# A change to a kernel

A Trainium2 kernel in Tile. Each change is traced through the code before it is run; then its result is given, and at the end why.

## The inputs

From the reference program:

~~~python
D_MODEL = 1024
BATCH = 1
SEQ = 1024
DEPTH = 1
GRID_W = 64
CTX_LEN = 256
N_MIXERS = 2
N_MOD = 6
NORM_EPS = 1e-6
NA_HEADS = 16
NA_HEAD_DIM = D_MODEL // NA_HEADS
NA_WIN_H = 8
NA_WIN_W = 16
HY_FILTER_WIDTH = 64
HY_EMB_DIM = 33
HY_BANDS = (HY_EMB_DIM - 1) // 2
HY_SHORT_WIDTH = 3
HY_DECAY_TARGET = 1e-2
HY_SHORT_DECAY_PCT = 0.3
HY_LONG_DECAY_PCT = 1.5
D_FF = 2816
FFN_CONV_WIDTH = 3
kernel_name = 'hybrid_na_hyena_diffusion_block'
~~~

The reference program's inputs, by name, type and shape:

~~~text
x: float32 [1, 1024, 1024]
c: float32 [1, 1024]
ctx: float32 [1, 256, 1024]
c_ctx: float32 [1024]
l0_w_mod: float32 [1024, 6144]
l0_b_mod: float32 [6144]
l0_norm1: float32 [1024]
l0_norm2: float32 [1024]
l0_na_w_qkv: float32 [1024, 3072]
l0_na_q_gain: float32 [64]
l0_na_k_gain: float32 [64]
l0_na_rpb: float32 [16, 15, 31]
l0_na_w_o: float32 [1024, 1024]
l0_ffn_w_up: float32 [1024, 5632]
l0_ffn_conv_w: float32 [3, 2816]
l0_ffn_conv_b: float32 [2816]
l0_ffn_w_down: float32 [2816, 1024]
l1_w_mod: float32 [1024, 6144]
l1_b_mod: float32 [6144]
l1_norm1: float32 [1024]
l1_norm2: float32 [1024]
l1_hy_w_in: float32 [1024, 3072]
l1_hy_b_in: float32 [3072]
l1_hy_short_w: float32 [3, 3072]
l1_hy_short_b: float32 [3072]
l1_hy_f_w1: float32 [33, 64]
l1_hy_f_b1: float32 [64]
l1_hy_f_w2: float32 [64, 64]
l1_hy_f_b2: float32 [64]
l1_hy_f_w3: float32 [64, 64]
l1_hy_f_b3: float32 [64]
l1_hy_f_wout: float32 [64, 2048]
l1_hy_f_freq: float32 [64]
l1_hy_d_bias: float32 [1024]
l1_hy_w_out: float32 [1024, 1024]
l1_hy_b_out: float32 [1024]
l1_ffn_w_up: float32 [1024, 5632]
l1_ffn_conv_w: float32 [3, 2816]
l1_ffn_conv_b: float32 [2816]
l1_ffn_w_down: float32 [2816, 1024]
~~~

## The kernel

This version passes the check below. Parts that the changes do not touch are left out, as marked.

~~~python
from contextlib import ExitStack
import numpy as np
import concourse.bass as bass
import concourse.tile as tile
from concourse import mybir
from concourse.masks import make_identity
from concourse._compat import with_exitstack
F32 = mybir.dt.float32
F32R = mybir.dt.float32r
AF = mybir.ActivationFunctionType
ALU = mybir.AluOpType
AX = mybir.AxisListType
PSUM = bass.MemoryType.PSUM
DRAM = bass.MemoryType.DRAM
P = 128
D = 1024
KC = D // P
SEQ = 1024
CTX = 256
ROWS, COLS = 16, 64
NB = 8
WH, WW = 8, 16
HEADS = 16
DH = 64
NPAIR = HEADS // 2
DFF = 2816
NF = DFF // P
EPS = 1e-6
SCALE = DH ** -0.5
NT = NB + CTX // P
TORD = [NB, NB + 1] + list(range(NB))
BIG = 1e30
HALF = 512
MW = 256
AHEAD = 1
# ... lines 36 to 41 stand in the diff
    nc = tc.nc
    PE, ACT, DVE, POOL, SP = nc.tensor, nc.scalar, nc.vector, nc.gpsimd, nc.sync
    def pool(name, bufs=1, space=None, side=None):
        kw = {}
        if space is not None:
            kw["space"] = space
        if side is not None:
            kw["side"] = side
        if space is not DRAM:
            kw["reuse_waits"] = "tile"
        return tc.tile_pool(name=name, bufs=bufs, **kw)
    def f(ap):
        return ap.bitcast(F32)
    xv = x.rearrange("(r b j) d -> b r j d", r=ROWS, b=NB, j=8)
    ov = out.rearrange("(r b j) d -> b r j d", r=ROWS, b=NB, j=8)
    const = ctx.enter_context(pool("const"))
    dram = ctx.enter_context(pool("dram", space=DRAM))
    ident = const.tile([P, P], F32, name="ident")
    make_identity(nc, ident)
    ones = const.tile([P, 1], F32, name="ones")
    POOL.memset(ones, 1.0)
    mhalf = const.tile([P, 4], F32, name="mhalf")
    POOL.memset(mhalf, -0.5)
    cc_sb = const.tile([P, KC, 2], F32, name="cc_sb")
    SP.dma_start(out=cc_sb, in_=cc)
    cs = const.tile([P, KC, 2], F32, name="cs")
    ACT.activation(cs, cc_sb, AF.Exp, scale=-1.0)
    DVE.tensor_scalar(cs, cs, 1.0, None, ALU.add)
    DVE.reciprocal(cs, cs)
    DVE.tensor_tensor(cs, cs, cc_sb, ALU.mult)
    c4 = const.tile([P, KC, 2, 2], F32R, name="c4")
    DVE.tensor_copy(c4[:, :, 0, :], cs)
    DVE.tensor_tensor(c4[:, :, 1, :], cs, f(c4[:, :, 0, :]), ALU.subtract)
    s1 = const.tile([P, KC, 2], F32, name="s1")
    b1 = const.tile([P, KC, 2], F32, name="b1")
    s2 = const.tile([P, KC], F32, name="s2")
# ... lines 78 to 88 stand in the diff
        htl[t] = slot(order[2 * i + 1], f"htl{t}", shape=(P, KC, P))
    wm = w_mod.rearrange("(k p) n -> p k n", p=P)
    wpool = ExitStack()
    wsb = wpool.enter_context(pool("wsb", side="right"))
    pstack = ctx.enter_context(ExitStack())
    ps = pstack.enter_context(pool("ps", space=PSUM))
    wq = {}
    wraw = {}
    def fetch_w(p, k):
        wraw[p, k] = wsb.tile([P, 3 * P], F32, tag="w", bufs=WB, name=f"wraw{p}_{k}")
        SP.dma_start(out=wraw[p, k], in_=w_qkv[p, k])
    def prep_w(p, k, raw=None):
        if raw is None:
            raw = wraw.pop((p, k))
        wh = wsb.tile([P, 3 * P], F32R, tag="w", bufs=WB, name=f"wh{p}_{k}")
        wl = wsb.tile([P, 3 * P], F32R, tag="w", bufs=WB, name=f"wl{p}_{k}")
        ACT.activation(wh, raw, AF.Copy)
        POOL.tensor_tensor(wl, raw, f(wh), ALU.subtract)
        wq[p, k] = (wh, wl)
    def norm_rows(t, sq, ss):
        ACT.activation(sq, t, AF.Square, accum_out=ss)
        DVE.tensor_scalar(ss, ss, 1.0 / D, EPS, ALU.mult, ALU.add)
        POOL.tensor_tensor(ss, ss, mhalf[:, 0:1], ALU.pow)
    att = ExitStack()
    sa = att.enter_context(pool("sa"))
    xin = {}
    def load_x(t):
        xt = sa.tile([P, D], F32, tag="pt", bufs=4, name=f"xt{t}")
        if t < NB:
            SP.dma_start(out=xt, in_=xv[t])
        else:
            SP.dma_start(out=xt, in_=ctxt[(t - NB) * P:(t - NB + 1) * P, :])
        xin[t] = xt
    def stats_x(t):
        ss = const.tile([P, 1], F32, tag="ss", bufs=3, name=f"ss{t}")
        norm_rows(xin[t], htl[t].rearrange("p a b -> p (a b)"), ss)
        DVE.tensor_scalar(xin[t], xin[t], ss, None, ALU.mult)
    def transpose_x(t):
        for g in range(2):
            pt = ps.tile([P, 4, P], F32, tag="tr", bufs=3, name=f"pt{t}_{g}")
            for k in range(4):
                PE.transpose(pt[:, k, :], xin[t][:, (4 * g + k) * P:(4 * g + k + 1) * P], ident)
            v = sa.tile([P, 4, P], F32, tag="p", bufs=4, name=f"hv{t}_{g}")
            j = 0 if t < NB else 1
            for k in range(4):
                kk = 4 * g + k
                sc, sh = s1[:, kk, j:j + 1], b1[:, kk, j:j + 1]
                if g == 0:
                    DVE.tensor_scalar(v[:, k, :], pt[:, k, :], sc, sh, ALU.mult, ALU.add)
                else:
                    ACT.activation(v[:, k, :], pt[:, k, :], AF.Identity, bias=sh, scale=sc)
            hh = hth[t][:, 4 * g:4 * g + 4, :]
            ACT.activation(hh, v, AF.Copy)
            (DVE if g == 0 else POOL).tensor_tensor(htl[t][:, 4 * g:4 * g + 4, :], v, f(hh), ALU.subtract)
    with pool("sm") as sm:
        segs = [1024, 1536, 0, 512]
        MB = 6
        mraw = {}
        def load_m(i):
            si, k2 = divmod(i, 4)
            mraw[i] = sm.tile([P, 2, HALF], F32, tag="mraw", bufs=MB, name=f"mraw{i}")
            SP.dma_start(out=mraw[i], in_=wm[:, 2 * k2:2 * k2 + 2, segs[si]:segs[si] + HALF])
        def load_w(i):
            raw = sm.tile([P, 2, 3 * P], F32, tag="wr0", bufs=4, name=f"wr0_{i}")
            SP.dma_start(out=raw, in_=w_qkv[0, 2 * i:2 * i + 2].rearrange("k p n -> p k n"))
            for k in range(2):
                prep_w(0, 2 * i + k, raw[:, k, :])
# ... lines 156 to 158 left out
        SP.dma_start(out=comb_sb, in_=comb)
        bcol = const.tile([P, 48], F32, name="bcol")
        SP.dma_start(out=bcol, in_=b_col)
        n1c = const.tile([P, KC], F32, name="n1c")
        SP.dma_start(out=n1c, in_=n1)
        n2c = const.tile([P, KC], F32, name="n2c")
        SP.dma_start(out=n2c, in_=n2)
        gain_sb = const.tile([P, 2], F32, name="gain_sb")
        SP.dma_start(out=gain_sb, in_=gains)
        cw = const.tile([P, NF, 3], F32, name="cw")
        SP.dma_start(out=cw, in_=conv_w)
        cb = const.tile([P, NF], F32, name="cb")
        SP.dma_start(out=cb, in_=conv_b)
        qg = const.tile([P, 1], F32, name="qg")
        DVE.tensor_scalar(qg, gain_sb[:, 0:1], -SCALE, None, ALU.mult)
# ... lines 174 to 176 left out
        pc = ps.tile([P, 2, KC, 2], F32, tag="po", bufs=1, name="pc")
        for si in range(4):
            pm = ps.tile([4, HALF], F32, tag="pq", bufs=2, name=f"pm{si}")
            for k2 in range(4):
                i = 4 * si + k2
                mh = sm.tile([P, 2, HALF], F32R, tag="mh", bufs=2, name=f"mh{i}")
                ml = sm.tile([P, 2, HALF], F32R, tag="ml", bufs=2, name=f"ml{i}")
                ACT.activation(mh, mraw[i], AF.Copy)
                DVE.tensor_tensor(ml, mraw[i], f(mh), ALU.subtract)
# ... lines 186 to 193 left out
                for k in range(2):
                    kk = 2 * k2 + k
                    lw = c4[:, kk, :, :].rearrange("p a b -> p (a b)")
                    PE.matmul(pm, lw, mh[:, k, :], start=(kk == 0), stop=False)
                    PE.matmul(pm, lw, ml[:, k, :], start=False, stop=(kk == KC - 1))
                if i in (13, 14):
                    stats_x(TORD[i - 13])
            row = sm.tile([4, HALF], F32, tag="mrow", bufs=1, name=f"mrow{si}")
            ACT.activation(row, pm, AF.Copy)
            for k in range(4):
                PE.matmul(pc[:, si // 2, 4 * (si % 2) + k, :], row[:, k * P:(k + 1) * P], comb_sb, start=True,
                          stop=True)
            if si == 1:
                DVE.tensor_tensor(s1, pc[:, 0], bcol[:, 8:16].unsqueeze(2).broadcast_to([P, KC, 2]), ALU.add)
                DVE.scalar_tensor_tensor(s1, s1, 1.0, n1c.unsqueeze(2).broadcast_to([P, KC, 2]), ALU.add, ALU.mult)
            if si == 3:
                DVE.tensor_tensor(b1, pc[:, 1], bcol[:, 0:8].unsqueeze(2).broadcast_to([P, KC, 2]), ALU.add)
        load_w(2)
        load_w(3)
    sb = att.enter_context(pool("att"))
    mi = sb.tile([P, 3 * P], F32, name="mi")
    SP.dma_start(out=mi, in_=mask_i)
    mr = sb.tile([P, ROWS], F32, name="mr")
    SP.dma_start(out=mr, in_=mask_r)
    bias = sb.tile([P, 5, 2 * P], F32, name="bias")
    POOL.memset(bias[:, 0, :], 0.0)
    pth, ptl = [], []
    def make_pt():
        for i in range(2):
            for l in (pth, ptl):
                l.append(sa.tile([P, 6, 2, P], F32R, tag="pt", bufs=4, name=f"pt{i}_{len(ptl)}"))
                POOL.memset(f(l[i][:, 0, 1, :]), 0.0)
                POOL.memset(f(l[i][:, 3, 0, :]), 0.0)
# ... lines 227 to 229 left out
    def qkv_gen(p):
        late = []
        for t in TORD:
            c0 = 0 if t < NB else P
            pq = ps.tile([P, 3 * P], F32, tag="pq", bufs=2, name=f"pq{p}_{t}")
            for k in range(KC):
                wh, wl = wq[p, k]
                PE.matmul(pq[:, c0:], hth[t][:, k, :], wh[:, c0:], start=(k == 0), stop=False)
                yield 1
                PE.matmul(pq[:, c0:], hth[t][:, k, :], wl[:, c0:], start=False, stop=False)
                yield 1
                PE.matmul(pq[:, c0:], htl[t][:, k, :], wh[:, c0:], start=False, stop=(k == KC - 1))
                if p + 1 == NPAIR and k == 0 and t in (2, 3, 4, 5):
                    wo_prep(t - 2)
# ... lines 244 to 246 left out
                if t == TORD[-1] and p + 1 < NPAIR:
                    prep_w(p + 1, k)
                    if k + WB - 16 < KC:
                        fetch_w(p + 1, k + WB - 16)
                yield 1
                if k == 3 and late:
                    for x in k_stack(p, late.pop()):
                        yield x
            n = (2 * P - c0) // DH
            sq = sb.tile([P, 4, DH], F32, tag="qsq", bufs=1, name=f"qsq{p}_{t}")
            ss = sb.tile([P, 4], F32, tag="qss", bufs=3, name=f"qss{p}_{t}")
            ACT.activation(sq[:, 4 - n:, :], pq[:, c0:2 * P].rearrange("p (h d) -> p h d", d=DH), AF.Square)
            DVE.tensor_reduce(ss[:, 4 - n:], sq[:, 4 - n:, :], axis=AX.X, op=ALU.add)
            DVE.tensor_scalar(ss[:, 4 - n:], ss[:, 4 - n:], 1.0 / DH, EPS, ALU.mult, ALU.add)
            POOL.tensor_tensor(ss[:, 4 - n:], ss[:, 4 - n:], mhalf[:, 4 - n:], ALU.pow)
            for h in range(2):
                v = sb.tile([P, 2, DH], F32R, tag="v", bufs=23, name=f"v{p}_{h}_{t}")
                pv = pq[:, 2 * P + h * DH:2 * P + (h + 1) * DH]
                ACT.activation(v[:, 0, :], pv, AF.Copy)
                DVE.tensor_tensor(v[:, 1, :], pv, f(v[:, 0, :]), ALU.subtract)
                vt[p, h, t] = v
                if t < NB:
                    q = sb.tile([P, 2, DH], F32, tag="q", bufs=14, name=f"q{p}_{h}_{t}")
                    DVE.tensor_tensor(q, pq[:, h * DH:(h + 1) * DH].unsqueeze(1).broadcast_to([P, 2, DH]),
                                      ss[:, h:h + 1].unsqueeze(2).broadcast_to([P, 2, DH]), ALU.mult)
                    qd[p, h, t] = q
            g, i = t // 2, t % 2
            if i == 0:
                kn[p, g] = sb.tile([P, 2, P], F32, tag="kn", bufs=2, name=f"kn{p}_{g}")
            DVE.tensor_tensor(kn[p, g][:, i, :].rearrange("p (h d) -> p h d", d=DH),
                              pq[:, P:2 * P].rearrange("p (h d) -> p h d", d=DH),
                              ss[:, 2:4].unsqueeze(2).broadcast_to([P, 2, DH]), ALU.mult)
            if t == TORD[0]:
                for h in range(2):
                    kst[p, h] = sb.tile([P, NT * P], F32R, tag="k", bufs=4, name=f"k{p}_{h}")
            if i == 1:
                late.append(g)
        for x in k_stack(p, late.pop()):
            yield x
    def k_stack(p, g):
        pt = ps.tile([P, 2, P], F32, tag="tr", bufs=3, name=f"kt{p}_{g}")
        for m in range(2):
            PE.transpose(pt[:, m, :], kn[p, g][:, m, :], ident)
        yield 2
        kdone.add((p, g))
        for h in range(2):
# ... lines 293 to 295 left out
            ACT.activation(ks[a:b], pt[a:b], AF.Copy, scale=kg[a:b])
            DVE.scalar_tensor_tensor(ks[o:o + DH], pt[a:b], kg[a:b], f(ks[a:b]), ALU.mult, ALU.subtract)
    def build_bias(hd):
        rt = sb.tile([P, 3, P], F32, tag="rpb", bufs=1, name=f"rpb{hd}")
        SP.dma_start(out=rt, in_=rpb_t[hd])
        m4 = mr.unsqueeze(2).broadcast_to([P, ROWS, 8])
        def part(i, j0):
            for j in range(2):
                POOL.tensor_tensor(bias[:, i, j * P:(j + 1) * P].rearrange("p (r c) -> p r c", c=8), m4,
                                   rt[:, j0 + j, :].rearrange("p (r c) -> p r c", c=8), ALU.subtract)
        part(3, 1)
        POOL.tensor_tensor(bias[:, 1:3, :].rearrange("p a b -> p (a b)")[:, :3 * P], mi,
                           rt.rearrange("p a b -> p (a b)"), ALU.subtract)
        part(4, 0)
    qst, pn, ctr = {}, {}, {}
    def stage_a(p, h, u):
        pt = ps.tile([P, 2, P], F32, tag="tr", bufs=3, name=f"qt{p}_{h}_{u}")
        for i in range(2):
            PE.transpose(pt[:, i, :], qd[p, h, 2 * u + i].rearrange("p a b -> p (a b)"), ident)
        qh = sb.tile([P, 2, P], F32R, tag="qh", bufs=2, name=f"qh{p}_{h}_{u}")
        ql = sb.tile([P, 2, P], F32R, tag="ql", bufs=2, name=f"ql{p}_{h}_{u}")
        ACT.activation(qh, pt, AF.Copy, scale=qg)
        DVE.scalar_tensor_tensor(ql, pt, qg, f(qh), ALU.mult, ALU.subtract)
        qst[p, h, u] = (qh, ql)
    def stage_b(p, h, t):
        qh, ql = qst[p, h, t // 2]
        lo, hi = max(t - 1, 0), min(t + 2, NB)
        nl = (hi - lo) * P
        s = ps.tile([P, 1024], F32, tag="s", bufs=1, name=f"s{p}_{h}_{t}")
        k = kst[p, h]
        for i, qq in enumerate((qh, ql)):
            PE.matmul(s[:, HALF:HALF + nl], qq[:, t % 2, :], k[:, lo * P:hi * P], start=(i == 0), stop=(i == 1))
            PE.matmul(s[:, HALF - CTX:HALF], qq[:, t % 2, :], k[:, SEQ:SEQ + CTX], start=(i == 0), stop=(i == 1))
        n = CTX + nl
        w = sa.tile([P, 640], F32, tag="p", bufs=4, name=f"p{p}_{h}_{t}")
        m = sb.tile([P, 3], F32, tag="m", bufs=4, name=f"m{p}_{h}_{t}")
        src, dst = s[:, CTX:CTX + n], w[:, :n]
        if t == 0 or t == NB - 1:
            e = 3 if t == 0 else 4
            bb = bias[:, 0:e + 1:e, :]
            src, dst = (a.rearrange("p (a b) -> p a b", b=CTX) for a in (src, dst))
        else:
            bb = bias.rearrange("p a b -> p (a b)")[:, :n]
        DVE.tensor_tensor_reduce(out=dst, in0=src, in1=bb, scale=1.0, scalar=3e38, op0=ALU.add, op1=ALU.min,
                                 accum_out=m[:, 0:1])
        ACT.activation(w[:, :n], w[:, :n], AF.Exp, bias=m[:, 0:1], scale=-1.0, accum_out=m[:, 1:2])
        DVE.reciprocal(m[:, 2:3], m[:, 1:2])
        POOL.tensor_tensor(w[:, :n], w[:, :n], m[:, 2:3].broadcast_to([P, n]), ALU.mult)
        pn[p, h, t] = w
    def stage_c(p, h, t):
        u, i = t // 2, t % 2
        lo, hi = max(t - 1, 0), min(t + 2, NB)
        nb = hi - lo
        b0 = lo - (2 * u - 1)
        w = pn.pop((p, h, t))
        th, tl = pth[u % 2], ptl[u % 2]
        pl = ps.tile([P, 3, P], F32, tag="tr", bufs=3, name=f"pl{p}_{h}_{t}")
        for j in range(nb):
            PE.transpose(pl[:, j, :], w[:, CTX + j * P:CTX + (j + 1) * P], ident)
        if i == 0:
            ctr[0] = ps.tile([P, 2, 2, P], F32, tag="tr", bufs=3, name=f"pc{p}_{h}_{u}")
        pc = ctr[0]
        for j in range(2):
            PE.transpose(pc[:, j, i, :], w[:, j * P:(j + 1) * P], ident)
        dh, dl = th[:, b0:b0 + nb, i, :], tl[:, b0:b0 + nb, i, :]
        ACT.activation(dh, pl[:, :nb, :], AF.Copy)
        DVE.tensor_tensor(dl, pl[:, :nb, :], f(dh), ALU.subtract)
        if i == 1:
            ACT.activation(th[:, 4:6], pc, AF.Copy)
            DVE.tensor_tensor(tl[:, 4:6], pc, f(th[:, 4:6]), ALU.subtract)
    def stage_d(p, h, u):
        th, tl = pth[u % 2], ptl[u % 2]
        po = ps.tile([P, 2 * P], F32, tag="po", bufs=1, name=f"po{p}_{h}_{u}")
        blks = [(j, 2 * u - 1 + j) for j in range(4) if 0 <= 2 * u - 1 + j < NB] + [(4, NB), (5, NB + 1)]
        for m, (j, kb) in enumerate(blks):
            v = vt[p, h, kb].rearrange("p a b -> p (a b)")
            PE.matmul(po, v, th[:, j].rearrange("p a b -> p (a b)"), start=(m == 0), stop=False)
            PE.matmul(po, v, tl[:, j].rearrange("p a b -> p (a b)"), start=False, stop=(m == len(blks) - 1))
        a, b = h * DH, (h + 1) * DH
        o = DH - a
        tmp = sb.tile([P, 2 * P], F32, tag="ot", bufs=1, name=f"ot{p}_{h}_{u}")
        res = sb.tile([P, 2 * P], F32, tag="or", bufs=2, name=f"or{p}_{h}_{u}")
        ACT.activation(tmp[a:b], po[o:o + DH], AF.Copy)
        DVE.tensor_tensor(res[a:b], po[a:b], tmp[a:b], ALU.add)
        SP.dma_start(out=o_dram[p, a:b, u * 2 * P:(u + 1) * 2 * P], in_=res[a:b])
    def mod_gen():
        order = [2, 3, 4, 5]
        for sgi in order:
            for hf in range(D // MW):
                s0 = sgi * D + hf * MW
                acc = sb.tile([P, MW], F32, tag="macc", bufs=1, name=f"macc{s0}")
                for k in range(KC):
                    raw = sb.tile([P, MW], F32, tag="mraw", bufs=2, name=f"mr{s0}_{k}")
                    SP.dma_start(out=raw, in_=wm[:, k, s0:s0 + MW])
                    if k == 0:
                        DVE.tensor_scalar(acc, raw, cs[:, k, 0:1], None, ALU.mult)
                    else:
                        DVE.scalar_tensor_tensor(acc, raw, cs[:, k, 0:1], acc, ALU.mult, ALU.add)
                    yield
                nk = MW // P
                if sgi in (2, 5):
                    pm = ps.tile([P, MW], F32, tag="tr", bufs=3, name=f"pmr{s0}")
                    br = sb.tile([1, MW], F32, tag="or", bufs=2, name=f"br{s0}")
                    SP.dma_start(out=br, in_=b_row[:, s0:s0 + MW])
                    PE.matmul(pm[0:1, :], ones, acc, start=True, stop=True)
                    DVE.tensor_tensor(br, pm[0:1, :], br, ALU.add)
                    gi = 0 if sgi == 2 else 1
                    SP.dma_start(out=g_dram[gi:gi + 1, hf * MW:(hf + 1) * MW], in_=br)
                else:
                    pm = ps.tile([P, nk], F32, tag="tr", bufs=3, name=f"pmc{s0}")
                    for k in range(nk):
                        PE.matmul(pm[:, k:k + 1], acc[:, k * P:(k + 1) * P], ones, start=True, stop=True)
                    dst = (b2 if sgi == 3 else s2)[:, nk * hf:nk * (hf + 1)]
                    DVE.tensor_tensor(dst, pm, bcol[:, sgi * 8 + nk * hf:sgi * 8 + nk * (hf + 1)], ALU.add)
                    if sgi == 4:
# ... lines 411 to 417 stand in the diff
            g1b.append(slot("gb", "g1b", F32))
            SP.dma_start(out=g1b[0], in_=g_dram[0:1, :].broadcast_to([P, D]))
        raw = slot("t4", f"wor{p}", F32)
        SP.dma_start(out=raw, in_=w_o[p * P:(p + 1) * P, :])
# ... lines 422 to 429 stand in the diff
        wo.append((wh, wl))
    def wo_part(t, half):
        raw = slot("r4", f"oraw{half}_{t}", F32, (P, HP, P))
        SP.dma_start(out=raw, in_=o_dram[half * HP:(half + 1) * HP, :, t * P:(t + 1) * P].rearrange("a p n -> p a n"))
        ohl = slot("t4", f"ohl{half}_{t}", shape=(P, 2, HP, P))
        oh, ol = ohl[:, 0], ohl[:, 1]
        ACT.activation(oh, raw, AF.Copy)
        DVE.tensor_tensor(ol, raw, f(oh), ALU.subtract)
        for hf in range(2):
            c = slice(hf * HALF, (hf + 1) * HALF)
            py = ps.tile([P, HALF], F32, tag="pq", bufs=2, name=f"py{half}_{t}_{hf}")
            for i in range(HP):
                wh, wl = wo[half * HP + i]
                PE.matmul(py, oh[:, i, :], wh[:, c], start=(i == 0), stop=False)
                PE.matmul(py, oh[:, i, :], wl[:, c], start=False, stop=False)
                PE.matmul(py, ol[:, i, :], wh[:, c], start=False, stop=(i == HP - 1))
# ... lines 446 to 458 stand in the diff
    fill = qkv_gen(0)
    load_x(TORD[3])
    stats_x(TORD[2])
    for i, t in enumerate(TORD):
        transpose_x(t)
        if i + 4 < NT:
            load_x(TORD[i + 4])
        if i + 3 < NT:
            stats_x(TORD[i + 3])
        if i >= AHEAD:
            while (0, 1, TORD[i - AHEAD]) not in vt:
                next(fill)
    make_pt()
    def filler(n):
        while n > 0:
            c = next(fill, None)
            if c is None:
                return
            n -= c
    def need(p, h, t):
        while (p, h, min(t + 1, NB - 1)) not in vt or (p, min(t + 1, NB - 1) // 2) not in kdone:
            filler(1)
    build_bias(0)
    need(0, 0, 1)
    stage_a(0, 0, 0)
    ns = len(steps)
    for si in range(ns + 4):
        if si < ns:
            p, h, t = steps[si]
            need(p, h, t)
            if h == 0 and t == 5:
                filler(10 ** 6)
                fill = qkv_gen(p + 1) if p + 1 < NPAIR else wo_first()
            stage_b(p, h, t)
            if t == NB - 1 and 2 * p + h + 1 < HEADS:
                build_bias(2 * p + h + 1)
        if si + 1 < ns and steps[si + 1][2] % 2 == 0:
            p, h, t = steps[si + 1]
            need(p, h, t)
            stage_a(p, h, t // 2)
        filler(6)
        if 0 <= si - 2 < ns:
            stage_c(*steps[si - 2])
        filler(5)
        if 0 <= si - 3 < ns and steps[si - 3][2] % 2 == 1:
            p, h, t = steps[si - 3]
            stage_d(p, h, t // 2)
        filler(5)
        next(mg, None)
        if si % 4:
            next(mg, None)
    for _ in mg:
        pass
    filler(10 ** 6)
# ... lines 513 to 540 stand in the diff
                kk = 4 * g + k
                if g == 0:
                    DVE.tensor_scalar(v[:, kk, :], pt[:, k, :], s2[:, kk:kk + 1], b2[:, kk:kk + 1], ALU.mult, ALU.add)
# ... lines 544 to 587 stand in the diff
            DVE.scalar_tensor_tensor(o, i, w, o, ALU.mult, ALU.add)
        tap(y8[:, :, 1:], g8[:, :, :7], w0)
        tap(y8[:, R:, 0:1], g8[:, :-R, 7:8], w0)
        tap(y8[:, 1:R, 0:1], g8[:, (NB - 1) * R:NB * R - 1, 7:8], w0)
        tap(y8[:, :, :7], g8[:, :, 1:], w2)
# ... lines 593 to 633 stand in the diff
    g = {k: np.asarray(v) for k, v in inputs.items()}
    ca = np.ascontiguousarray
    def col(v):
        return ca(v.reshape(-1, P).T)
    r, j = np.meshgrid(np.arange(ROWS), np.arange(8), indexing="ij")
    r, j = r.reshape(-1), j.reshape(-1)
    dr = r[None, :] - r[:, None]
    dc = np.stack([8 * b + j[None, :] - j[:, None] for b in (-1, 0, 1)], 1)
    r0 = np.clip(r - WH // 2, 0, ROWS - WH)
    okr = (np.arange(ROWS)[None, :] >= r0[:, None]) & (np.arange(ROWS)[None, :] < r0[:, None] + WH)
    okc = (dc >= -(WW // 2)) & (dc < WW // 2)
    ok = okr[:, r][:, None, :] & okc
    mask_i = np.where(ok, 0.0, BIG).astype(np.float32).reshape(P, 3 * P)
    mask_r = np.where(okr, 0.0, BIG).astype(np.float32)
    ir = np.clip(dr + WH - 1, 0, 2 * WH - 2)[:, None, :]
    ic = np.clip(dc + WW - 1, 0, 2 * WW - 2)
    rpb_t = ca(g["l0_na_rpb"][:, ir, ic])
    wq = g["l0_na_w_qkv"].reshape(KC, P, 3, NPAIR, P).transpose(3, 0, 1, 2, 4).reshape(NPAIR, KC, P, 3 * P)
    wu = g["l0_ffn_w_up"].reshape(KC, P, 2, NF, P).transpose(2, 3, 1, 0, 4)
    cc = np.stack([g["c"].reshape(-1), g["c_ctx"].reshape(-1)], -1).reshape(KC, P, 2).transpose(1, 0, 2)
    gains = np.stack([np.tile(g["l0_na_q_gain"], 2), np.tile(g["l0_na_k_gain"], 2)], -1)
    arrays = dict(
        x=g["x"].reshape(SEQ, D), ctxt=g["ctx"].reshape(CTX, D), cc=cc, w_mod=g["l0_w_mod"],
        b_col=col(g["l0_b_mod"]), b_row=g["l0_b_mod"].reshape(1, -1), n1=col(g["l0_norm1"]), n2=col(g["l0_norm2"]),
        w_qkv=wq, gains=gains, rpb_t=rpb_t, mask_i=mask_i, mask_r=mask_r, w_o=g["l0_na_w_o"], w_up=wu,
        conv_w=g["l0_ffn_conv_w"].reshape(3, NF, P).transpose(2, 1, 0), conv_b=col(g["l0_ffn_conv_b"]),
        w_down=g["l0_ffn_w_down"], comb=np.array([[1, 0], [0, 1], [1, 0], [0, 1]], np.float32))
    nc = _bacc.Bacc("TRN2", target_bir_lowering=False, num_devices=1)
    feeds, args = {}, {}
    for name, a in arrays.items():
        feeds[f"in_{name}_dram"] = ca(a)
        args[name] = nc.dram_tensor(f"in_{name}_dram", a.shape, mybir.dt.from_np(a.dtype), kind="ExternalInput").ap()
    args["out"] = nc.dram_tensor("out_0_dram", (SEQ, D), F32, kind="ExternalOutput").ap()
    with tile.TileContext(nc, schedule_with_timeline_sim=True) as tc:
        block_kernel(tc, **args)
    r = _run(nc, [feeds], core_ids=[0])
    return r.results[0]["out_0_dram"].reshape(1, SEQ, D)
~~~

## The check

Each version is built for the chip and then run in the instruction-level simulator with its race detector on. The run must end, and the outputs must be finite and agree with the reference within bounds. A version can fail by a data race, a semaphore race, a deadlock, NaN or inf, wrong values, a read of memory that it has not written, or a refusal by the build. The simulator fills memory that was never written with NaN and refuses most reads of bytes that still belong to an earlier tile. Tile gives a tile its slot at its first write; tiles of one tag take their slots in the order in which the code first writes them, while other ready work may be reordered; a deadlock over slots is found when the kernel is built. The race detector takes semaphore waits and drains, with what follows from them, as order. Queue order serves between TensorE's matmuls and transposes, except in the row-tile case below; on another engine it does not order a compute instruction's write after an earlier compute instruction's read, whatever the distance. It also counts as data races, when nothing orders them, two engines on one PSUM bank and 32-partition quadrant, reads included; two matmuls from different row tiles of one tiling mode into one bank and quadrant; and two Pool instructions in which different Q7 cores both read or both write the same 16 partitions, the cores being counted from each operand's start partition. A wait on an engine's compute instruction covers its earlier compute instructions. Most reads of SBUF or PSUM bytes last written under another tensor's name are refused, padding included.

## Change 1, to the kernel above

~~~diff
--- before.py
+++ after.py
@@ -36,6 +36,13 @@
 WB = 20
 FT = -2
 WS = 512
+TP = [0, 4, 1, 5, 2, 6, 3, 7]
+GROUPS = [2, 3, 3, 3]
+LA, LB = 3, 2
+DA, DB = (2, 1, 7), (2, 1, 7)
+UA = 6
+WORD = (1, 2, 6, 5, 7, 3, 4)
+DORD = (2, 1, 5, 6, 3, 7, 4)
 @with_exitstack
 def block_kernel(ctx, tc, x, ctxt, cc, w_mod, b_col, b_row, n1, n2, w_qkv, gains, rpb_t, mask_i, mask_r, w_o,
                  w_up, conv_w, conv_b, w_down, comb, out):
@@ -78,11 +85,13 @@
     b2 = const.tile([P, KC], F32, name="b2")
     o_dram = dram.tile([NPAIR, P, SEQ], F32, name="o_dram")
     g_dram = dram.tile([2, D], F32, name="g_dram")
+    x1_dram = dram.tile([NB, P, D], F32, name="x1_dram")
+    act_dram = dram.tile([NF // 2, P, 7, HALF], F32, name="act_dram")
     big = ctx.enter_context(pool("big", side="right"))
-    SLOTS = dict(gb=1, t4=2, wa=8, r4=1, rh=4, rl=4)
+    SLOTS = dict(gb=1, t4=2, wa=6, wx=2, r4=1, rh=4, rl=4)
     def slot(tag, name, dt=F32R, shape=(P, D)):
         return big.tile(list(shape), dt, tag=tag, bufs=SLOTS[tag], name=name)
-    order = ["gb", "t4", "t4"] + ["wa"] * 8 + ["r4"] + ["rh"] * 4 + ["rl"] * 4
+    order = ["gb", "t4", "t4"] + ["wa"] * 6 + ["wx"] * 2 + ["r4"] + ["rh"] * 4 + ["rl"] * 4
     hth, htl = {}, {}
     for i, t in enumerate(TORD):
         hth[t] = slot(order[2 * i], f"hth{t}", shape=(P, KC, P))
@@ -411,7 +420,7 @@
                         DVE.scalar_tensor_tensor(dst, dst, 1.0, n2c[:, nk * hf:nk * (hf + 1)], ALU.add, ALU.mult)
                 yield
     xpool = ctx.enter_context(ExitStack())
-    x1, wo, g1b = [], [], []
+    x1, wo, g1b, xsb = {}, [], [], []
     HP = NPAIR // 2
     def wo_prep(p):
         if not g1b:
@@ -422,8 +431,8 @@
         lo, hi = slice(0, WS), slice(WS, D)
         DVE.tensor_tensor(raw[:, lo], raw[:, lo], g1b[0][:, lo], ALU.mult)
         POOL.tensor_tensor(raw[:, hi], raw[:, hi], g1b[0][:, hi], ALU.mult)
-        wh = slot("wa" if p < HP else "rh", f"woh{p}")
-        wl = slot("wa" if p < HP else "rl", f"wol{p}")
+        wh = slot(("wa" if p < HP - 1 else "wx") if p < HP else "rh", f"woh{p}")
+        wl = slot(("wa" if p < HP - 1 else "wx") if p < HP else "rl", f"wol{p}")
         ACT.activation(wh, raw, AF.Copy)
         DVE.tensor_tensor(wl[:, lo], raw[:, lo], f(wh[:, lo]), ALU.subtract)
         POOL.tensor_tensor(wl[:, hi], raw[:, hi], f(wh[:, hi]), ALU.subtract)
@@ -446,13 +455,13 @@
             DVE.tensor_tensor(x1[t][:, c], py, x1[t][:, c], ALU.add)
     def wo_first():
         wpool.close()
-        xsb = xpool.enter_context(pool("xsb", side="right"))
-        x1.extend(xsb.tile([P, D], F32, name=f"x1_{t}") for t in range(NB))
-        for t in range(NB):
+        xsb.append(xpool.enter_context(pool("xsb", side="right")))
+        x1.update((t, xsb[0].tile([P, D], F32, tag="x1", bufs=NB, name=f"x1_{t}")) for t in TP)
+        for i, t in enumerate(TP):
             SP.dma_start(out=x1[t], in_=xv[t])
             wo_part(t, 0)
-            if t < HP:
-                wo_prep(HP + t)
+            if i < HP:
+                wo_prep(HP + i)
             yield 20
     steps = [(p, h, t) for p in range(NPAIR) for h in range(2) for t in range(NB)]
     mg = mod_gen()
@@ -513,28 +522,26 @@
     att.close()
     ff = ctx.enter_context(ExitStack())
     usb = ff.enter_context(pool("ffn"))
-    h2h = [usb.tile([P, KC, HALF], F32R, name=f"h2h{i}") for i in range(2)]
-    h2l = [usb.tile([P, KC, HALF], F32R, name=f"h2l{i}") for i in range(2)]
-    def prep_up(fc, part):
-        wh = slot("wa", f"uh{fc}_{part}", shape=(P, KC, P))
-        wl = slot("wa", f"ul{fc}_{part}", shape=(P, KC, P))
-        raw = slot("wa", f"uraw{fc}_{part}", F32, (P, KC, P))
-        SP.dma_start(out=raw, in_=w_up[part, fc])
-        for i in range(2):
-            c = slice(4 * i, 4 * i + 4)
-            ACT.activation(wh[:, c], raw[:, c], AF.Copy)
-            POOL.tensor_tensor(wl[:, c], raw[:, c], f(wh[:, c]), ALU.subtract)
-        return wh, wl
+    BT = {}
+    btags = ["bA"] * 12 + ["bB"] * 10 + ["wa"] * 6
+    for i, op in enumerate(WORD):
+        for j in range(4):
+            tag = btags[4 * i + j]
+            hl, kk = ("h", "l")[j // 2], j % 2
+            if tag == "wa":
+                BT[op, hl, kk] = slot(tag, f"b{op}{hl}{kk}", shape=(P, 2, HALF))
+            else:
+                BT[op, hl, kk] = usb.tile([P, 2, HALF], F32R, tag=tag, bufs=12 if tag == "bA" else 10,
+                                          name=f"b{op}{hl}{kk}")
     def h2_tile(t):
-        xn = slot("wa", f"xn{t}", F32)
+        SP.dma_start(out=x1_dram[t], in_=x1[t])
+        xn = slot("wx", f"xn{t}", F32)
         ss = const.tile([P, 1], F32, tag="ss", bufs=3, name=f"ss2{t}")
-        i, m = t // 4, t % 4
         norm_rows(x1[t], xn, ss)
         DVE.tensor_scalar(xn, x1[t], ss, None, ALU.mult)
-        v = xn.rearrange("p (k n) -> p k n", n=P)
+        v = x1[t].rearrange("p (k n) -> p k n", n=P)
         for g in range(2):
             pt = ps.tile([P, 4, P], F32, tag="tr", bufs=3, name=f"pt2{t}_{g}")
-            c = slice(4 * g, 4 * g + 4)
             for k in range(4):
                 PE.transpose(pt[:, k, :], xn[:, (4 * g + k) * P:(4 * g + k + 1) * P], ident)
             for k in range(4):
@@ -544,44 +551,105 @@
                 else:
                     ACT.activation(v[:, kk, :], pt[:, k, :], AF.Identity, bias=b2[:, kk:kk + 1],
                                    scale=s2[:, kk:kk + 1])
-            hh = h2h[i][:, c, m * P:(m + 1) * P]
-            ACT.activation(hh, v[:, c], AF.Copy)
-            DVE.tensor_tensor(h2l[i][:, c, m * P:(m + 1) * P], v[:, c], f(hh), ALU.subtract)
-    wup = {}
-    for t in range(NB):
+        return v
+    def split_b(op, m, src):
+        c = slice(m * P, (m + 1) * P)
+        for kk in range(2):
+            h, l = BT[op, "h", kk][:, :, c], BT[op, "l", kk][:, :, c]
+            r = src[:, 2 * kk:2 * kk + 2, :]
+            ACT.activation(h, r, AF.Copy)
+            DVE.tensor_tensor(l, r, f(h), ALU.subtract)
+    vv = {}
+    for t in TP:
         wo_part(t, 1)
-        h2_tile(t)
-        if t == 4:
-            wup[0, 1] = prep_up(0, 1)
-    wup[0, 0] = prep_up(0, 0)
-    g2b = slot("gb", "g2b", F32)
-    SP.dma_start(out=g2b, in_=g_dram[1:2, :].broadcast_to([P, D]))
-    acts, wds = {}, {}
-    def prep_down(fc):
-        wh = usb.tile([P, D], F32R, tag="dh", bufs=3, name=f"dh{fc}")
-        wl = usb.tile([P, D], F32R, tag="dl", bufs=3, name=f"dl{fc}")
-        for i in range(2):
-            raw = usb.tile([P, HALF], F32, tag="draw", bufs=2, name=f"draw{fc}_{i}")
-            c = slice(i * HALF, (i + 1) * HALF)
-            SP.dma_start(out=raw, in_=w_down[fc * P:(fc + 1) * P, c])
-            POOL.tensor_tensor(raw, raw, g2b[:, c], ALU.mult)
-            ACT.activation(wh[:, c], raw, AF.Copy)
-            POOL.tensor_tensor(wl[:, c], raw, f(wh[:, c]), ALU.subtract)
-        wds[fc] = (wh, wl)
-    def up_part(w, pu, split=False):
-        wh, wl = w
-        for i in ([0, 1] if split else [None]):
-            for k in range(KC):
-                for n, (ww, hh) in enumerate(((wh, h2h), (wh, h2l), (wl, h2h))):
-                    for j in ((0, 1) if i is None else (i,)):
-                        PE.matmul(pu[j], ww[:, k, :], hh[j][:, k, :], start=(k == 0 and n == 0),
-                                  stop=(k == KC - 1 and n == 2))
-    def up(fc):
-        pg = ps.tile([P, SEQ], F32, tag="s", bufs=1, name=f"pg{fc}")
-        up_part(wup.pop((fc, 1)), [pg[:, :HALF], pg[:, HALF:]], fc == 0)
-        y = slot("t4", f"y{fc}", F32)
-        ACT.activation(y, pg, AF.Identity, bias=cb[:, fc:fc + 1], scale=cw[:, fc, 1:2])
-        y8, g8 = (a.rearrange("p (m j) -> p m j", j=8) for a in (y, pg))
+        vv[t] = h2_tile(t)
+        if t < 4:
+            split_b(1, t, vv[t][:, :4])
+            split_b(2, t, vv[t][:, 4:])
+        else:
+            m = t - 4
+            b11, b21, b12, b22 = vv[m][:, :4], vv[m][:, 4:], vv[t][:, :4], vv[t][:, 4:]
+            split_b(3, m, b22)
+            POOL.tensor_tensor(b22, b22, b12, ALU.subtract)
+            DVE.tensor_tensor(b12, b12, b11, ALU.subtract)
+            POOL.tensor_tensor(b11, b22, b11, ALU.add)
+            DVE.tensor_tensor(b21, b21, b11, ALU.subtract)
+            split_b(7, m, b22)
+            split_b(5, m, b12)
+            split_b(6, m, b11)
+            split_b(4, m, b21)
+    NP2 = NF // 2
+    lo_, hi_ = slice(0, HALF), slice(HALF, SEQ)
+    uraw, uop = {}, {}
+    parts = [(i, part) for i in range(NP2) for part in (1, 0)]
+    useq = [(0, 1, 1), (0, 1, 2), (0, 0, 1), (0, 0, 2)] + [(0, part, op) for part in (1, 0) for op in WORD[2:]]
+    useq += [(i, part, op) for i, part in parts[2:] for op in WORD]
+    cnt = [0]
+    def xslot(name, dt=F32, shape=(P, 2, HALF)):
+        return xsb[0].tile(list(shape), dt, tag="x1", bufs=NB, name=name)
+    def raw_up(i, part):
+        r = [xslot(f"ur{i}_{part}_{m}") for m in range(3)]
+        for m in range(2):
+            SP.dma_start(out=r[m], in_=w_up[part, 2 * i + m].rearrange("p (a k) n -> p a (k n)", a=2))
+        a11, a12, a21, a22, t1, t2 = (r[m // 2][:, m % 2] for m in range(6))
+        DVE.tensor_tensor(t1, a21, a22, ALU.add)
+        DVE.tensor_tensor(a21, a11, a21, ALU.subtract)
+        DVE.tensor_tensor(t2, t1, a11, ALU.subtract)
+        uraw[i, part] = {1: a11, 2: a12, 6: t2, 5: t1, 7: a21, 3: a12, 4: a22}
+    def prep_up(i, part, op):
+        if (i, part) == (0, 1) and op in (1, 2):
+            s = xslot(f"u{i}_{part}_{op}", F32R)
+        else:
+            s = slot(("rh", "rl")[cnt[0] % 2], f"u{i}_{part}_{op}", shape=(P, 2, HALF))
+            cnt[0] += 1
+        r = uraw[i, part]
+        if op == 3:
+            DVE.tensor_tensor(r[3], r[2], r[6], ALU.subtract)
+        ACT.activation(s[:, 0], r[op], AF.Copy)
+        POOL.tensor_tensor(s[:, 1], r[op], f(s[:, 0]), ALU.subtract)
+        uop[i, part, op] = s
+        if op == 4 and parts.index((i, part)) + 2 < len(parts):
+            raw_up(*parts[parts.index((i, part)) + 2])
+    def up_mm(s, op, bank, start):
+        w = s.rearrange("p a (k n) -> p a k n", n=P)
+        for k in range(4):
+            bh, bl = (BT[op, hl, k // 2][:, k % 2, :] for hl in ("h", "l"))
+            for n, (a, b) in enumerate(((w[:, 0, k], bh), (w[:, 0, k], bl), (w[:, 1, k], bh))):
+                PE.matmul(bank, a, b, start=(start and k == 0 and n == 0), stop=(k == 3 and n == 2),
+                          skip_group_check=True)
+    def up_part(i, part, p1, res):
+        if part:
+            x, y, z = (ps.tile([P, HALF], F32, tag="tr", bufs=3, name=f"pg{i}_{j}") for j in range(3))
+        else:
+            x, y, z = (ps.tile([P, HALF], F32, tag=tg, bufs=n, name=f"pa{i}_{j}")
+                       for j, (tg, n) in enumerate((("pq", 2), ("pq", 2), ("po", 1))))
+        tmp = slot("r4", f"tmp{i}_{part}", F32, (P, 2, HALF))
+        u2, u3 = tmp[:, 0], tmp[:, 1]
+        def put(row, c, bank, other):
+            o = res[row][:, c]
+            if part and other is None:
+                ACT.activation(o, bank, AF.Copy)
+            elif part:
+                DVE.tensor_tensor(o, bank, other, ALU.add)
+            elif other is None:
+                DVE.tensor_tensor(o, bank, o, ALU.mult)
+            else:
+                DVE.tensor_tensor(other, bank, other, ALU.add)
+                if i == 0 and c is lo_ and row == 0:
+                    late.append((o, other))
+                else:
+                    DVE.tensor_tensor(o, other, o, ALU.mult)
+        for op in WORD:
+            bank = {2: z, 5: y, 3: y}.get(op, x)
+            up_mm(uop.pop((i, part, op)), op, bank, op in (1, 2, 5))
+            if op in (1, 6, 7):
+                ACT.activation({1: p1, 6: u2, 7: u3}[op], bank, AF.Copy)
+            else:
+                put(*{2: (0, lo_, z, p1), 5: (1, hi_, y, u3), 3: (0, hi_, y, u2), 4: (1, lo_, x, None)}[op])
+            yield
+    def conv(fc, g, y):
+        ACT.activation(y, g, AF.Identity, bias=cb[:, fc:fc + 1], scale=cw[:, fc, 1:2])
+        y8, g8 = (a.rearrange("p (m j) -> p m j", j=8) for a in (y, g))
         w0, w2 = cw[:, fc, 0:1], cw[:, fc, 2:3]
         R = ROWS
         def tap(o, i, w):
@@ -593,41 +661,133 @@
         tap(y8[:, :-R, 7:8], g8[:, R:, 0:1], w2)
         tap(y8[:, (NB - 1) * R:NB * R - 1, 7:8], g8[:, 1:R, 0:1], w2)
         ACT.activation(y, y, AF.Gelu)
-        if fc + 1 < NF:
-            wup[fc + 1, 1] = prep_up(fc + 1, 1)
-        pa = [ps.tile([P, HALF], F32, tag="tr", bufs=3, name=f"pa{fc}_{i}") for i in range(2)]
-        up_part(wup.pop((fc, 0)), pa)
-        for i in range(2):
-            c = slice(i * HALF, (i + 1) * HALF)
-            DVE.tensor_tensor(y[:, c], pa[i], y[:, c], ALU.mult)
-        ah = slot("rh", f"ah{fc}")
-        al = slot("rl", f"al{fc}")
-        ACT.activation(ah, y, AF.Copy)
-        DVE.tensor_tensor(al, y, f(ah), ALU.subtract)
-        acts[fc] = (ah, al)
-        if fc + 1 < NF:
-            wup[fc + 1, 0] = prep_up(fc + 1, 0)
-        prep_down(fc)
-    def down(f0):
-        last = f0 + 2 >= NF
-        for t in range(NB):
-            for hf in range(2):
-                c = slice(hf * HALF, (hf + 1) * HALF)
-                pd = ps.tile([P, HALF], F32, tag="pq", bufs=2, name=f"pd{f0}_{t}_{hf}")
-                for i in range(2):
-                    ah, al = (a[:, t * P:(t + 1) * P] for a in acts[f0 + i])
-                    wh, wl = (a[:, c] for a in wds[f0 + i])
-                    PE.matmul(pd, ah, wh, start=(i == 0), stop=False)
-                    PE.matmul(pd, ah, wl, start=False, stop=False)
-                    PE.matmul(pd, al, wh, start=False, stop=(i == 1))
-                DVE.tensor_tensor(x1[t][:, c], pd, x1[t][:, c], ALU.add)
-            if last:
-                SP.dma_start(out=ov[t], in_=x1[t])
-    for fc in range(NF):
-        up(fc)
-        if fc >= 2 and fc % 2 == 0:
-            down(fc - 2)
-    down(NF - 2)
+    AI = {1: 0, 2: 1, 4: 2, 5: 3, 6: 4, 7: 5, 3: 6}
+    def finish(i, y):
+        SP.dma_start(out=act_dram[i, :, 0, :], in_=y[0][:, lo_])
+        SP.dma_start(out=act_dram[i, :, 1:3, :], in_=y[1].rearrange("p (a b) -> p a b", b=HALF))
+        sa_ = slot("wx", f"sa{i}", F32, (P, 2, HALF))
+        sb_ = slot("wx", f"sb{i}", F32, (P, 2, HALF))
+        DVE.tensor_tensor(sa_[:, 0], y[0][:, hi_], y[1][:, hi_], ALU.add)
+        DVE.tensor_tensor(sa_[:, 1], sa_[:, 0], y[0][:, lo_], ALU.subtract)
+        DVE.tensor_tensor(sb_[:, 0], y[0][:, lo_], y[0][:, hi_], ALU.subtract)
+        DVE.tensor_tensor(sb_[:, 1], y[1][:, lo_], sa_[:, 1], ALU.subtract)
+        SP.dma_start(out=act_dram[i, :, 3:5, :], in_=sa_)
+        SP.dma_start(out=act_dram[i, :, 5:7, :], in_=sb_)
+    raw_up(0, 1)
+    prep_up(0, 1, 1)
+    prep_up(0, 1, 2)
+    raw_up(0, 0)
+    nprep, gens, g, y, late = 2, {}, {}, {}, []
+    for k, (i, part, op) in enumerate(useq):
+        while nprep < min(k + 1 + UA, len(useq)):
+            prep_up(*useq[nprep])
+            nprep += 1
+        if (i, part) not in gens:
+            if part:
+                p1 = slot("gb", f"p1_{i}", F32, (P, 2, HALF))
+                g[i] = [slot("wx", f"g{i}_{m}", F32) for m in range(2)]
+                y[i] = [slot("t4", f"y{i}_{m}", F32) for m in range(2)]
+            gens[i, part] = up_part(i, part, p1[:, 1 - part], g[i] if part else y[i])
+        next(gens[i, part])
+        if op == WORD[-1]:
+            if part:
+                for m in range(2):
+                    conv(2 * i + m, g[i][m], y[i][m])
+                for o, p in late:
+                    DVE.tensor_tensor(o, p, o, ALU.mult)
+                late.clear()
+            else:
+                finish(i, y[i])
+    g2b = slot("gb", "g2b", F32)
+    SP.dma_start(out=g2b, in_=g_dram[1:2, :].broadcast_to([P, D]))
+    xt = ps.tile([P, 2, HALF], F32, tag="s", bufs=1, name="dx")
+    tr = [ps.tile([P, HALF], F32, tag="tr", bufs=3, name=f"dtr{j}") for j in range(3)]
+    pq = [ps.tile([P, HALF], F32, tag="pq", bufs=2, name=f"dpq{j}") for j in range(2)]
+    po = ps.tile([P, HALF], F32, tag="po", bufs=1, name="dpo")
+    X = [xt[:, 0], xt[:, 1], tr[0], tr[1]]
+    Y = [pq[0], pq[1], po, tr[2]]
+    acc = []
+    groups, c0 = [], 0
+    for n in GROUPS:
+        groups.append(list(range(c0, c0 + n)))
+        c0 += n
+    seq = [(n, op) for n in range(len(groups)) for op in DORD]
+    raws, opa, opb = {}, {}, {}
+    rt = [0]
+    def load_raw(c):
+        for m in range(2):
+            if rt[0] % 14 < 8:
+                r = xsb[0].tile([P, D], F32, tag="x1", bufs=NB, name=f"dr{c}_{m}")
+            else:
+                r = slot("wa", f"dr{c}_{m}", F32)
+            rt[0] += 1
+            fc = 2 * c + m
+            SP.dma_start(out=r, in_=w_down[fc * P:(fc + 1) * P, :])
+            POOL.tensor_tensor(r, r, g2b, ALU.mult)
+            raws[c, m] = r
+    def prep_a(q):
+        n, op = seq[q]
+        for c in groups[n]:
+            s = usb.tile([P, 2, HALF], F32R, tag="bA", bufs=12, name=f"da{c}_{op}")
+            SP.dma_start(out=f(s[:, 1]), in_=act_dram[c, :, AI[op], :])
+            ACT.activation(s[:, 0], f(s[:, 1]), AF.Copy)
+            (DVE if op in DA else POOL).tensor_tensor(s[:, 1], f(s[:, 1]), f(s[:, 0]), ALU.subtract)
+            opa[op, c] = s
+    def prep_b(q):
+        n, op = seq[q]
+        if op == 2:
+            for g_ in ([0, 1] if n == 0 else [n + 1]):
+                if g_ < len(groups):
+                    for c in groups[g_]:
+                        load_raw(c)
+        for c in groups[n]:
+            s = usb.tile([P, 2, HALF], F32R, tag="bB", bufs=10, name=f"db{c}_{op}")
+            r0, r1 = raws[c, 0], raws[c, 1]
+            b11, b12, b21, b22 = r0[:, lo_], r0[:, hi_], r1[:, lo_], r1[:, hi_]
+            if op == 5:
+                DVE.tensor_tensor(b12, b12, b11, ALU.subtract)
+            if op == 6:
+                DVE.tensor_tensor(b12, b22, b12, ALU.subtract)
+            if op == 7:
+                DVE.tensor_tensor(b22, b12, b11, ALU.subtract)
+            if op == 4:
+                DVE.tensor_tensor(b21, b21, b12, ALU.subtract)
+            src = {2: b21, 1: b11, 5: b12, 6: b12, 3: b22, 7: b22, 4: b21}[op]
+            ACT.activation(s[:, 0], src, AF.Copy)
+            (DVE if op in DB else POOL).tensor_tensor(s[:, 1], src, f(s[:, 0]), ALU.subtract)
+            opb[op, c] = s
+    def down_mm(q):
+        n, op = seq[q]
+        start, cs_, bank = op in (2, 1, 5), groups[n], (Y if op in (2, 5, 3) else X)
+        row, col = {2: (0, 0), 1: (0, 0), 5: (1, 1), 6: (0, 1), 3: (0, 1), 7: (1, 1), 4: (1, 0)}[op]
+        last = n == len(groups) - 1
+        for j in range(4):
+            o = bank[j]
+            for ci, c in enumerate(cs_):
+                a, b = opa[op, c], opb[op, c]
+                ah, al = (a[:, i, j * P:(j + 1) * P] for i in range(2))
+                PE.matmul(o, ah, b[:, 0], start=(start and ci == 0), stop=False, skip_group_check=True)
+                PE.matmul(o, ah, b[:, 1], start=False, stop=False, skip_group_check=True)
+                PE.matmul(o, al, b[:, 0], start=False, stop=(ci == len(cs_) - 1), skip_group_check=True)
+            t = j + 4 * row
+            d = acc[t][:, col * HALF:(col + 1) * HALF]
+            DVE.tensor_tensor(d, o, d, ALU.add)
+            if last and op in (1, 3, 7, 4):
+                SP.dma_start(out=ov[t, :, :, col * HALF:(col + 1) * HALF], in_=d)
+    for q in range(LB):
+        prep_b(q)
+    for q in range(LA):
+        prep_a(q)
+    for t in range(NB):
+        a_ = slot(("rh", "rl")[t % 2], f"acc{t}", F32)
+        SP.dma_start(out=a_, in_=x1_dram[t])
+        acc.append(a_)
+    for q in range(len(seq)):
+        if q + LB < len(seq):
+            prep_b(q + LB)
+        if q + LA < len(seq):
+            prep_a(q + LA)
+        down_mm(q)
 def kernel(**inputs):
     import concourse.bacc as _bacc
     from concourse.bass_utils import run_bass_kernel_spmd as _run
~~~

### Trace

1. The diff, hunk by hunk.
   - Constants: TP, GROUPS, LA/LB, DA/DB, UA, WORD=(1,2,6,5,7,3,4), DORD.
   - DRAM tiles x1_dram and act_dram. Tag "wa" goes from 8 to 6 slots, and "wx" is new with 2.
   - x1 becomes a dict whose tiles share tag "x1", 8 slots. wo_prep(3) moves to "wx". wo_first walks TP.
   - h2h/h2l become BT, 28 tiles in bA (12), bB (10) and wa (6). h2_tile saves x1 to DRAM and writes v over x1. split_b is new.
   - The up projection becomes seven products per (i, part) on tags tr, pq and po, with temporaries in gb, r4, wx and t4. Act operands go to act_dram.
   - The down projection becomes seven products per group, with bA/bB operands and acc in rh/rl.

2. Slot counts. `order` holds 1+2+6+2+1+4+4 = 20 names for 2·10 tiles. In the last pair, wo_prep(0) at t=2 and wo_prep(1) at t=3 need four "wa". Tiles htl9, hth0, htl0, hth1 and htl1 are finished, which makes five. wo_prep(2) at t=4 needs a sixth, hth2, finished after t=2. wo_prep(3) at t=5 takes the two "wx" slots, htl2 and hth3, both finished. No cycle.

3. Space. "big" stays at 20·4 KiB and xsb at 32 KiB. The ffn pool was 64+24+4 = 92 KiB and is now 22·4 = 88 KiB. PSUM tags stay at 3+2+1+2 = 8 banks. It fits.

4. B operands. TP gives 0,4,1,5,… so vv[m] exists when t=m+4. After `split_b(3, m, b22)`, b22 becomes B22−B12, b12 becomes B12−B11, b11 becomes B22−B12+B11 = T2, and b21 becomes B21−T2. These are T3, T1, T2 and −T4 of the seven-product scheme. Are x1 bytes lost when v overwrites them? `SP.dma_start(out=x1_dram[t], in_=x1[t])` precedes the overwrite, and Tile adds the wait. Closed.

5. BT tags. Ops 1, 2, 6 fill bA. Ops 5, 7 and the two h tiles of 3 fill bB. The l tiles of 3 and the four of 4 fill "wa", six in all. Their first writes come at t=4, after wo 0..2 had their last reads in wo_first. Closed.

6. raw_up. w_up[part, fc] is [P, KC, P], and the rearrange gives [P, 2, 512]. The lines set t1 = A21+A22, a21 = A11−A21 and t2 = t1−A11. prep_up for op 3 sets a12 = A12−t2 after op 2 has been prepared. The values are the scheme's S1, S3, S2 and S4. The first raws take 3+2+3 = 8 "x1" slots. raw_up(1,1) comes after prep of (0,1,4), whose three raws have then had their last reads. Closed.

7. Prepared operands in rh/rl. At step k items up to k+6 exist. Item k+6 reuses the slot of item k−2, whose matmuls are already emitted. No deadlock.

8. up_part, first trip (i=0, part=1). x, y, z are the three "tr" banks. `tmp = slot("r4", ...)` gives u2 = tmp[:, 0] and u3 = tmp[:, 1]. By the order of WORD:
   - op 1: x = P1 (start), copied to p1.
   - op 2: z = P2 (start), `put(0, lo_, z, p1)` gives C11. p1 is already written.
   - op 6: x = P1+P6 (no start, so it accumulates), copied to u2. This is tmp's first write and covers only half 0.
   - op 5: y = P5 (start), then `5: (1, hi_, y, u3)`.
   
   Who writes u3 before this read? Its only writer is `ACT.activation({1: p1, 6: u2, 7: u3}[op], bank, AF.Copy)` with op 7, and 7 follows 5 in WORD.

9. Could another line fill u3 earlier? The generator runs one op per `next`. For i=0 the useq is (0,1,1), (0,1,2), (0,0,1), (0,0,2), then `for op in WORD[2:]`, that is 6, 5, 7, 3, 4 for part 1. The fifth product of the run is (0,1,6), the sixth is (0,1,5) and the seventh is (0,1,7). tmp0_1 is a new tile, and no DMA or memset touches it. Its one "r4" slot last held an oraw tile of wo_part. So with part=1, `DVE.tensor_tensor(o, bank, other, ALU.add)` reads 512 columns of tmp0_1 that were never written under that name. Reordering cannot help: a dependency tracker sees the read traced before the write and makes the op 7 copy wait for it.

10. Might the sum be formed differently, so that op 5 does not need U3? C22 = P1+P6+P7+P5. Bank y holds only P5 here, and no later line adds P7 into g[1][:, hi_], since op 3 goes to (0, hi_) and op 4 to (1, lo_). The value would be wrong even with readable bytes. The finding stands.

11. Remaining ops. Op 7 makes x = U3. Op 3 makes y = P5+P3 and is put with u2, which gives C12. Op 4 makes x = U3+P4′, which gives C21. On part 0 with i=0, C11 goes to p1[:, 1] and waits in `late` until conv has filled y. That ordering is sound. tmp0_0 is first written at its own op 6, after part 1's last tmp read, so the single r4 slot does not lock.

12. PSUM flags. The Trainium skill's PSUM page says a starting matmul clears the bits of the whole bank in the quadrants it writes. x, y and z are each a full 512-column bank, and each has one start per chain, so no clear hits a neighbour. ScalarE reads of x and VectorE reads of y between chained matmuls are synchronised by Tile, and the same page allows such reads of a partial sum.

13. conv and finish. g is written at (0,lo), (0,hi), (1,lo), (1,hi) before conv. sa_/sb_ in "wx" come after g's last reads. The entries A11, A12, A22, S1, S2, S3, S4 match AI. The act_dram pieces 0, 1:3, 3:5, 5:7 cover all seven.

14. Down. DORD is 2,1,5,6,3,7,4. Y starts on 2 and 5, and X starts on 1. Here each product is added to acc directly: op 5 to (1,1) and op 7, with X = U3, also to (1,1). The sum in acc is therefore the same in either order. T3 comes as T2−B11 after op 3 has read b22. bA needs (3+1)·3 = 12 of 12 and bB needs 3·3 = 9 of 10. The raws peak at 12 of 14. The acc tiles take rh/rl after the up operands are done. Closed.

15. Weighing. Slots, space, bank use and the algebra of the down half hold. The up half consumes u3 one product before it is made, on every schedule, first at (0,1,5). That slot still holds the bytes of an oraw tile, so the expected first failure is the simulator refusing the read. The NaN and wrong-value consequences lie behind it.

Verdict before the run: it reads memory that it has not written, or goes out of bounds (chance of passing: 3 in 100).

### Result

The version read memory that it had not written, or went out of bounds.

~~~text
RuntimeError: Attempt to read data for sbuf tensor tmp0_1_10422 (id: 1642) accessed memory that's potentially conflicting with
  - htl3_101 (line 93, id: 27)
~~~

## Trying a fix

Steps 8 and 9 found it: `tmp0_1` is their tile. The refusal names `htl3`, not an oraw tile: `order[11]` is "r4", and oraw covers only the first 512 of its columns, so u3's half still belongs to `htl3`. WORD must put 7 before 5; DORD needs no change.

~~~diff
--- before.py
+++ after.py
@@ -42,5 +42,5 @@
 DA, DB = (2, 1, 7), (2, 1, 7)
 UA = 6
-WORD = (1, 2, 6, 5, 7, 3, 4)
+WORD = (1, 2, 6, 7, 5, 3, 4)
 DORD = (2, 1, 5, 6, 3, 7, 4)
 @with_exitstack
~~~

Op 7 now copies P1+P6+P7 to u3 before op 5 adds P5. Bank y still starts on 5 and continues on 3, and x still runs 1, 6, 7, 4. Operands 5 and 7 are prepared independently and both stay in bB, so the slot counts and space hold. The same tuple orders useq and BT. The unexecuted down half remains the main risk, with its raw and operand slots and its split output stores. Chance of passing: 82 in 100.

The patched version passed the check.

The pass confirms that 7 before 5 removes the refusal and that no second fault shows in the simulator; the patched version was not run on a chip. It cures the fault: `u3` is written before it is read, and C22 gets the right sum. All seven products stay. It gives up two overlaps: op 7 now follows op 6 directly on x, and op 3 follows op 5 directly on y. The matmuls of 7 wait for the copy of x to u2, and those of 3 for `put`'s read of y, with no product between.

## Why change 1 failed

The deciding rule is the check's: most reads of SBUF or PSUM bytes last written under another tensor's name are refused, VectorE's read of `u3` here among them. It goes by bytes, so a first write to one half of a tile does not make the other half readable. Before the change "r4" passed from `htl3` to the oraw tiles alone, whose DMA fills every column that is read.

A chip would be harmed too. By the code, the failing order adds stale bytes to P5 and never brings the right U3 into g[1][:, hi_] (not run).

The trace in hindsight. Step 8 decided it, and step 9 confirmed that no interleaving fills `u3` in time.

Step 15 is false in "That slot still holds the bytes of an oraw tile": an oraw tile is 4·128·4 = 2048 bytes per partition and covers only the `u2` half. The half read, bytes 2048 to 4095, held `htl3`.

Recounting gives the same figures elsewhere: 92 against 88 KiB, 8 PSUM banks, 8 first "x1" tiles, 12 of 12 bA, 9 of 10 bB, 12 of 14 raws. Step 10's wrong C22 has the same root and goes with it: in the patched version u3 holds P1+P6+P7 when op 5 adds it. The patched version's pass supports, for the simulator, the closings on slots, PSUM flags and the down half.

To carry over. Where a temporary is written and read in parts, list for each part the op that writes it and the op that reads it, in the order in which the code runs them. To name stale bytes, compare the byte lengths of the slot's earlier tiles.
